# A change to a kernel

A Trainium2 kernel in Tile. Each change is traced through the code before it is run; then its result is given, and at the end why.

## The inputs

From the reference program:

~~~python
D_MODEL = 1024
BATCH = 1
SEQ = 1024
DEPTH = 1
CTX_LEN = 256
GRID_W = 64
D_MIX = D_MODEL
D_S5 = D_MIX // 2
S5_GROUP = 16
S5_GROUPS = D_S5 // S5_GROUP
S5_STATE = 64
D_GDN = D_MIX - D_S5
GDN_HEAD = 128
GDN_HEADS = D_GDN // GDN_HEAD
CHUNK = 64
CONV_K = 3
N_DIR = 2
P_IN = 2 * D_S5 + 4 * D_GDN + 2 * N_DIR * GDN_HEADS
DEEPNORM_ALPHA = (2.0 * DEPTH) ** 0.25
DEEPNORM_BETA = (8.0 * DEPTH) ** -0.25
LN_EPS = 1e-5
NORM_EPS = 1e-6
kernel_name = "hybrid_s5_gdn_prefix_dit_block"
_first_inputs = setup_inputs
_narrow_inputs = setup_inputs
~~~

The reference program's inputs, by name, type and shape:

~~~text
x: float32 [1, 1024, 1024]
c: float32 [1, 1024]
ctx: float32 [1, 256, 1024]
c_ctx: float32 [1024]
w_ada: float32 [1, 1024, 3072]
b_ada: float32 [1, 3072]
w_in: float32 [1, 1024, 3088]
s5_lambda_re: float32 [1, 2, 32, 64]
s5_lambda_im: float32 [1, 2, 32, 64]
s5_log_dt: float32 [1, 2, 32]
s5_b_re: float32 [1, 2, 32, 64, 16]
s5_b_im: float32 [1, 2, 32, 64, 16]
s5_c_re: float32 [1, 2, 32, 16, 64]
s5_c_im: float32 [1, 2, 32, 16, 64]
s5_d: float32 [1, 512]
w_glu: float32 [1, 512, 512]
b_glu: float32 [1, 512]
conv_w: float32 [1, 3, 3, 1536]
gdn_a_log: float32 [1, 2, 4]
gdn_dt_bias: float32 [1, 2, 4]
gdn_norm_w: float32 [1, 128]
w_out: float32 [1, 1024, 1024]
ln_g: float32 [1, 1024]
ln_b: float32 [1, 1024]
~~~

## The kernel

This version passes the check below. Parts that the changes do not touch are left out, as marked.

~~~python
import math
from contextlib import ExitStack
import concourse.bass as bass
import concourse.tile as tile
from concourse import mybir
from concourse.masks import make_identity
from concourse._compat import with_exitstack
F32 = mybir.dt.float32
F32R = mybir.dt.float32r
F16 = mybir.dt.float16
BF16 = mybir.dt.bfloat16
I32 = mybir.dt.int32
AF = mybir.ActivationFunctionType
ALU = mybir.AluOpType
AX = mybir.AxisListType
PSUM = bass.MemoryType.PSUM
P = 128
D = 1024
NK = D // P
LAT = 1024
CTX = 256
TOK = LAT + CTX
NG = 32
GC = 16
T8 = 8
NCH = LAT // T8
NCX = CTX // T8
NST = NCH + NCX
HEADS = 4
GW = 64
NT = TOK // P
GH = LAT // GW
MAGIC = 12582912.0
ALPHA = 2.0 ** 0.25
# ... lines 35 to 64 left out
):
    nc = tc.nc
    V, S, G, T, Q = nc.vector, nc.scalar, nc.gpsimd, nc.tensor, nc.sync
    per = ctx.enter_context(tc.tile_pool(name="per", bufs=1))
    pH, pW = ExitStack(), ExitStack()
    psA = pH.enter_context(tc.tile_pool(name="psA", bufs=4, space=PSUM))
    psW = pW.enter_context(tc.tile_pool(name="psW", bufs=2, space=PSUM, side="right"))
    def bankA(nm):
        return psA.tile([P, 512], F32, tag="acc", name=nm)
    def bankW(nm):
        return psW.tile([P, 512], F32, tag="w", name=nm)
    def bankE(nm):
        return psW.tile([P, 512], F32, tag="e", name=nm)
    def bc(ap, shape):
        return ap.to_broadcast(shape)
    ident = per.tile([P, P], F32, name="ident")
    make_identity(nc, ident)
    sel = per.tile([P, 2], F32, name="sel")
# ... lines 83 to 88 left out
    ones = per.tile([P, P], F32, name="ones")
    V.memset(ones, 1.0)
    id16 = per.tile([P, P], F16, name="id16")
    V.tensor_copy(id16, ident)
    idbf = per.tile([P, P], BF16, name="idbf")
    V.tensor_copy(idbf, ident)
    nid2k = per.tile([P, P], F16, name="nid2k")
    V.tensor_scalar(nid2k, ident, -2048.0, None, op0=ALU.mult)
    i1k = per.tile([P, P], F16, name="i1k")
    V.tensor_scalar(i1k, ident, 1024.0, None, op0=ALU.mult)
    tri = per.tile([P, 2, P], F32, name="tri")
    trir = per.tile([P, 2, P], F32R, name="trir")
    negm = per.tile([P, 2, P], BF16, name="negm")
    lvm = per.tile([P, 6, 2, 2, 64], BF16, name="lvm")
    bm2 = per.tile([P, P], F16, name="bm2")
    half = per.tile([P, 2, 7], F32, name="half")
    cond = per.tile([P, NK, 32], F32, name="cond")
    craw = per.tile([P, 2, NK], F32, name="craw")
    wba = per.tile([P, NK, 16], F32, name="wba")
    a8r = per.tile([P, NG, 2], F32, name="a8r")
    a8i = per.tile([P, NG, 2], F32, name="a8i")
    gam = per.tile([P, TOK // P, 16], F32, name="gam")
    cwt = per.tile([P, 12, 9], F32, name="cwt")
# ... lines 112 to 121 left out
    def quads(n):
        return [(i, min(4, n - i)) for i in range(0, n, 4)]
    def mm3(ps, lh, ll, rh, rl, first, last):
        T.matmul(ps, ll, rh, start=first, stop=False)
        T.matmul(ps, lh, rl, start=False, stop=False)
        return T.matmul(ps, lh, rh, start=False, stop=last)
    hp = pH.enter_context(tc.tile_pool(name="hp", bufs=1))
    pC = ExitStack()
    hc = pC.enter_context(tc.tile_pool(name="hc", bufs=1))
    wp = pW.enter_context(tc.tile_pool(name="wp", bufs=1, side="right"))
    ld = pW.enter_context(tc.tile_pool(name="ld", bufs=2, side="right"))
    cvp = pW.enter_context(tc.tile_pool(name="cvp", bufs=2, side="right"))
    pr = ExitStack()
    sp = pr.enter_context(tc.tile_pool(name="sp", bufs=1, side="right"))
    trs = sp.tile([P, 2, P], F32, tag="efv", name="trs", bufs=1)
    V.memset(tri, 1.0)
    V.memset(trs, 1.0)
    for t, i, base, cm, step in ((tri, 0, 0, -1, 1), (tri, 1, 0, 1, -1), (trs, 1, -1, -1, 1), (trs, 0, -1, 1, -1)):
# ... lines 140 to 150 left out
    def hblk(k, t0, tn):
        if t0 < LAT:
            return h_hi[k][:, t0:t0 + tn], h_lo[k][:, t0:t0 + tn]
        return c_hi[k][:, t0 - LAT:t0 - LAT + tn], c_lo[k][:, t0 - LAT:t0 - LAT + tn]
    def c5(shape, nm, tag):
        return cvp.tile(shape, F32, tag=tag, name=nm)
    def wslot(nm, dt=F32R):
        return wp.tile([P, 2048], dt, tag="w8", name=nm, bufs=2)
    def u4(nm, dt=F32, n=1024):
        return ld.tile([P, n], dt, tag="u4", name=nm, bufs=4)
    def wr4(nm):
        return ld.tile([P, 1024], F32, tag="wr", name=nm, bufs=2)
    s5 = {}
    def s5_lam():
        lnat = sp.tile([NG, 2, P], F32, name="lnat")
        dt = sp.tile([P, NG], F32, name="dt")
        for d in range(2):
            S.dma_start(lnat[:, 0, d * 64:(d + 1) * 64], lam_re[0, d])
            S.dma_start(lnat[:, 1, d * 64:(d + 1) * 64], lam_im[0, d])
            S.dma_start(dt[d * 64:(d + 1) * 64, :], log_dt[0, d:d + 1, :].to_broadcast([64, NG]))
        return lnat, dt
    def s5_lamT(lnat, dt):
        pl = bankW("pl")
        for i in range(2):
            T.transpose(pl[:, i * NG:(i + 1) * NG], lnat[:, i, :], ident[:NG, :NG])
        lam = sp.tile([P, 2, NG], F32, name="lam")
        V.tensor_copy(lam, pl[:, :2 * NG].rearrange("p (a b) -> p a b", a=2))
        s5.update(dt=dt, lam=lam, spk=sp.tile([P, 8, 336], F32, name="spk"))
    def s5_load():
        bn = []
        for i, src in enumerate((b_re, b_im)):
            for d in range(2):
                bn.append(ld.tile([NG, 1024], F32, tag="wr" if i == 0 else "u4", name=f"bn{i}{d}", bufs=4 if i else 2))
                Q.dma_start(bn[-1], src[0, d].rearrange("g p c -> g (p c)"))
        cnt = sp.tile([P, 2, 4, P], F32, tag="etc", name="cnt", bufs=2)
# ... lines 186 to 206 left out
    def s5_small():
        lr, li, dt = s5["lam"][:, 0, :], s5["lam"][:, 1, :], s5["dt"]
        ntmp = [0]
        def tmp():
            ntmp[0] += 1
            return sp.tile([P, NG], F32, tag="s5t", name=f"s5t{ntmp[0]}", bufs=14)
        def rnd(src, mul, add=0.0):
            o = tmp()
            if add:
                V.tensor_scalar(o, src, mul, add, op0=ALU.mult, op1=ALU.add)
                V.tensor_scalar(o, o, MAGIC, None, op0=ALU.add)
            else:
                V.tensor_scalar(o, src, mul, MAGIC, op0=ALU.mult, op1=ALU.add)
            V.tensor_scalar(o, o, -MAGIC, None, op0=ALU.add)
            return o
        def pexp(src):
# ... lines 223 to 228 left out
            ki = sp.tile([P, NG], I32, tag="s5i", name=f"s5i{ntmp[0]}", bufs=2)
# ... lines 230 to 241 left out
        mag = sp.tile([P, NG], F32, name="mag")
# ... lines 243 to 247 left out
        V.scalar_tensor_tensor(out=r, in0=kf, scalar=-1.5703125, in1=y, op0=ALU.mult, op1=ALU.add)
        V.scalar_tensor_tensor(out=r, in0=kf, scalar=-4.837512969970703125e-4, in1=r, op0=ALU.mult, op1=ALU.add)
        V.scalar_tensor_tensor(out=r, in0=kf, scalar=-7.54978995489188216e-8, in1=r, op0=ALU.mult, op1=ALU.add)
# ... lines 251 to 255 left out
        V.scalar_tensor_tensor(out=sn, in0=sn, scalar=-1.6666654611e-1, in1=z, op0=ALU.add, op1=ALU.mult)
        V.scalar_tensor_tensor(out=sn, in0=sn, scalar=1.0, in1=r, op0=ALU.add, op1=ALU.mult)
# ... lines 258 to 260 left out
        V.scalar_tensor_tensor(out=cs, in0=cs, scalar=4.166664568298827e-2, in1=z, op0=ALU.add, op1=ALU.mult)
        V.scalar_tensor_tensor(out=cs, in0=cs, scalar=-0.5, in1=z, op0=ALU.add, op1=ALU.mult)
        V.tensor_scalar(cs, cs, 1.0, None, op0=ALU.add)
        f4 = rnd(kf, 0.25, -0.375)
        q4 = tmp()
        V.scalar_tensor_tensor(out=q4, in0=f4, scalar=-4.0, in1=kf, op0=ALU.mult, op1=ALU.add)
        hb = rnd(q4, 0.5, -0.25)
        b0 = tmp()
        V.scalar_tensor_tensor(out=b0, in0=hb, scalar=-2.0, in1=q4, op0=ALU.mult, op1=ALU.add)
# ... lines 270 to 274 left out
        pw = sp.tile([P, 2, 9, NG], F32, name="pw")
# ... lines 276 to 282 left out
        V.tensor_tensor(t1, t1, t2, op=ALU.subtract)
# ... lines 284 to 302 left out
        V.tensor_tensor(t3, t3, t4, op=ALU.subtract)
        V.tensor_mul(wi, t3, den)
        m1 = sp.tile([P, NG, GC], F32, tag="efv", name="m1", bufs=1)
        def cmul(o0, x0, y0, n):
            yr = bc(pw[:, 0, y0:y0 + 1, :], [P, n, NG])
            yi = bc(pw[:, 1, y0:y0 + 1, :], [P, n, NG])
            xr, xi = pw[:, 0, x0:x0 + n, :], pw[:, 1, x0:x0 + n, :]
            u1 = m1.rearrange("p g c -> p (g c)")[:, :n * NG].rearrange("p (n g) -> p n g", n=n)
            V.tensor_mul(u1, xi, yi)
            V.tensor_mul(pw[:, 0, o0:o0 + n, :], xr, yr)
            V.tensor_tensor(pw[:, 0, o0:o0 + n, :], pw[:, 0, o0:o0 + n, :], u1, op=ALU.subtract)
            V.tensor_mul(u1, xi, yr)
            V.tensor_mul(pw[:, 1, o0:o0 + n, :], xr, yi)
            V.tensor_add(pw[:, 1, o0:o0 + n, :], pw[:, 1, o0:o0 + n, :], u1)
# ... lines 317 to 319 left out
        ep = sp.tile([P, 2, 8, NG], F32, name="ep")
# ... lines 321 to 331 left out
    def s5_mats():
        bn, cn, wr, wi, m1, ep, spk = (s5[n] for n in ("bn", "cn", "wr", "wi", "m1", "ep", "spk"))
        bt = sp.tile([P, 2, NG, GC], F32, tag="efc", name="bt", bufs=2)
# ... lines 335 to 352 left out
        def q4(t):
            return t.rearrange("p (q j) c -> p q j c", q=8)
# ... lines 355 to 360 left out
        V.tensor_tensor(bb[0], bb[0], mq, op=ALU.subtract)
# ... lines 362 to 365 left out
        s5.update(spk=spk, ep=ep)
    def cplx_chunk(cr, ci, pr, pi, conj, ch, tv, tg, E2):
        shp = [P, 4, 8, GC]
        cr, ci = bc(cr[:, :, None, :], shp), bc(ci[:, :, None, :], shp)
# ... lines 370 to 373 left out
        V.tensor_tensor(vr, cr, pr, op=ALU.mult)
        V.tensor_tensor(tv, ci, pi, op=ALU.mult)
        V.tensor_tensor(vr, vr, tv, op=ALU.add if conj else ALU.subtract)
# ... lines 377 to 419 left out
    def s5_inject():
        for q in range(8):
            ech = sp.tile([P, 4, 2, P], F32, tag="efc", name=f"e{q}", bufs=2)
            tv = sp.tile([P, 4, 8, GC], F32, tag="efv", name=f"e{q}v", bufs=1)
            tg = sp.tile([P, 4, 8, GC], F32, tag="efg", name=f"e{q}g", bufs=1)
# ... lines 425 to 427 left out
            et = sp.tile([P, 4, 2, P], F32, tag="etc", name=f"et{q}", bufs=2)
# ... lines 429 to 437 left out
    badd = per.tile([P, 16], F32, name="badd")
    brow = sp.tile([16, P], F32, name="brow")
# ... lines 440 to 464 left out
    def u_mm(hf, k):
        w = wu[hf, k // 2]
        for s in range(8):
            mm3(
                ups[hf][s // 2][:, (s % 2) * 256:(s % 2) * 256 + 256],
                h_hi[k][:, s:LAT:8], h_lo[k][:, s:LAT:8],
                w[:, 0, k % 2, :], w[:, 1, k % 2, :], k == 0 and s % 2 == 0, k == NK - 1 and s % 2 == 1,
            )
    pba = bankW("pba")
    for k in range(NK):
        xk = hp.tile([P, 8, P], F32, tag=f"hh{k}", name=f"xk{k}")
        xc = hc.tile([P, 2, P], F32, tag=f"ch{k}", name=f"xc{k}")
# ... lines 477 to 479 left out
        for i in range(2):
            if k < 4:
                w = hp.tile([P, NK, P], F32, tag=f"h{'hl'[i]}{4 + k}", name=f"wad{k}_{i}")
# ... lines 483 to 499 left out
        pas = ld.tile([P, 256], F32, tag="pas", name=f"pas{k}", bufs=1)
# ... lines 501 to 504 left out
        ss = ld.tile([P, 4], F32, tag="ss", name=f"ss{k}")
# ... lines 506 to 517 left out
        h_hi[k] = hp.tile([P, LAT], F32R, tag=f"hh{k}", name=f"h_hi{k}")
        V.tensor_copy(h_hi[k], raw[:, :LAT])
        h_lo[k] = hp.tile([P, LAT], F32R, tag=f"hl{k}", name=f"h_lo{k}")
        V.tensor_tensor(h_lo[k], raw[:, :LAT], h_hi[k].bitcast(F32), op=ALU.subtract)
        c_hi[k] = hc.tile([P, CTX], F32R, tag=f"ch{k}", name=f"c_hi{k}")
        V.tensor_copy(c_hi[k], raw[:, LAT:])
        c_lo[k] = hc.tile([P, CTX], F32R, tag=f"cl{k}", name=f"c_lo{k}")
# ... lines 525 to 538 left out
    def u_half(hf):
# ... lines 540 to 554 left out
        ucs = ld.tile([P, 2, 256], F32, tag="u4", name=f"ucs{hf}", bufs=4)
# ... lines 556 to 614 left out
    def recur(m0, m1):
        for m in range(m0, m1):
            prev, cur = ebuf[:, m - 1], ebuf[:, m]
            ta = rtp.tile([P, NG, 2], F32, tag="rta", name=f"rta{m}")
            tb = rtp.tile([P, NG, 2], F32, tag="rtb", name=f"rtb{m}")
            G.tensor_tensor(ta, prev, a8r, op=ALU.mult)
            G.tensor_tensor(tb, prev[:, :, ::-1], a8i, op=ALU.mult)
            G.tensor_tensor(ta, ta, cur, op=ALU.add)
            G.tensor_tensor(cur, ta, tb, op=ALU.add)
# ... lines 624 to 640 left out
    def conv_tile(typ, hd):
        t = typ * 4 + hd
        nm = "qkv"[typ] + str(hd)
# ... lines 644 to 648 left out
        for ps, t0, tn in pss:
# ... lines 650 to 694 left out
        kss = ld.tile([P, NT], F32, tag="kss", name=f"kss{hd}")
        for i0, n4 in quads(NT):
# ... lines 697 to 699 left out
            for j in range(n4):
                jk = ld.tile([P, P], F32, tag="jk", name=f"jk{hd}_{i0}_{j}", bufs=1)
# ... lines 702 to 710 left out
        kT = c5([P, NT, P], "kT" + nm, "kk")
# ... lines 712 to 717 left out
    def z_tile(grp, ct):
        nm = f"z{grp}{ct}"
        pss = proj((512 if grp == 0 else 2560) + ct * P, nm, False)
        so = c5([P, TOK], "cs" + nm, "kk")
        for ps, t0, tn in pss:
            S.activation(so[:, t0:t0 + tn], ps[:, :tn], AF.Silu)
        S.dma_start(d_z[grp, ct], so[:, :LAT])
# ... lines 725 to 727 left out
    d_y = tc.dram_tile([8, 2, P, 512], F32, name="d_y")
# ... lines 729 to 772 left out
    def split(dhi, dlo, src):
        S.activation(dhi, src, AF.Copy)
        V.tensor_tensor(dlo, src, dhi.bitcast(F32), op=ALU.subtract)
    def gate_stage():
        selb = ld.tile([P, P], F32, tag="jk", name="selb", bufs=1)
# ... lines 778 to 803 left out
    def glu_weights():
        for ct in range(4):
            wr_ = wr4(f"wgr{ct}")[:, :512].rearrange("p (k c) -> p k c", k=4)
            Q.dma_start(wr_, w_glu[0, :, ct * P:(ct + 1) * P].rearrange("(k p) c -> p k c", p=P))
            wgt = u4(f"wgt{ct}", F32R).rearrange("p (s k c) -> p s k c", s=2, k=4)
            split(wgt[:, 0], wgt[:, 1], wr_)
            wgts.append(wgt)
    def glu_stage():
        bgl = per.tile([P, 4], F32, name="bgl")
        Q.dma_start(bgl, b_glu[0].rearrange("(t p) -> p t", p=P))
        gh = [wslot(f"g_hi{h2}").rearrange("p (k f) -> p k f", k=4) for h2 in range(2)]
        gl_ = glp.tile([P, 4, LAT], F32R, name="g_lo")
# ... lines 816 to 843 left out
    def head(hd):
        for typ in (1, 2, 0):
            conv_tile(typ, hd)
# ... lines 847 to 867 left out
    gr = per.tile([P, 2, 8], F32, name="gr")
    Q.dma_start(gr[:, 0, :], a_log.rearrange("o d h -> o (d h)").to_broadcast([P, 8]))
    Q.dma_start(gr[:, 1, :], dt_bias.rearrange("o d h -> o (d h)").to_broadcast([P, 8]))
    nea = sp.tile([P, 8], F32, name="nea")
    S.activation(nea, gr[:, 0, :], AF.Exp)
    V.tensor_scalar(nea, nea, -1.0, None, op0=ALU.mult)
    def gt(nm):
        return per.tile([P, 2, NT, HEADS], F32, name=nm)
    def dview(off):
        return gam[:, :, off:off + 8].rearrange("p n (d h) -> p d n h", d=2)
    def v4(t):
        return t.rearrange("p d n h -> p d (n h)")
# ... lines 880 to 882 left out
    gtmp = ld.tile([P, 256], F32, tag="pas", name="gtmp", bufs=1)
    gtmq = ld.tile([P, P], F32, tag="jk", name="gtmq", bufs=1)
# ... lines 885 to 888 left out
        V.tensor_tensor(yb, ya, yb, op=ALU.min)
        S.activation(yb, yb, AF.Exp)
        V.tensor_scalar(yz, yb, 2.0, None, op0=ALU.add)
# ... lines 892 to 897 left out
        V.scalar_tensor_tensor(out=v4(yq), in0=v4(yq), scalar=1.0, in1=v4(yz), op0=ALU.add, op1=ALU.mult)
        V.tensor_scalar(ya, ya, 0.0, None, op0=ALU.max)
        V.scalar_tensor_tensor(out=v4(yq), in0=v4(yq), scalar=2.0, in1=v4(ya), op0=ALU.mult, op1=ALU.add)
# ... lines 901 to 913 left out
    ghi = per.tile([P, 2, NT, HEADS], F32R, name="ghi")
# ... lines 915 to 917 left out
    V.tensor_tensor(glo, gg, ghf, op=ALU.subtract)
    u_half(0)
    gx = per.tile([P, 2, 3, NT, HEADS], F32, name="gx")
# ... lines 921 to 931 left out
    grt = ld.tile([P, 256], F32, tag="pas", name="grt", bufs=1)
# ... lines 933 to 939 left out
    pidx = sp.tile([P, 1], I32, name="pidx")
    G.iota(pidx, pattern=[[0, 1]], base=0, channel_multiplier=1)
    bits = sp.tile([P, 7], I32, name="bits")
# ... lines 943 to 946 left out
    bid = sp.tile([P, 7], I32, name="bid")
    bidf = sp.tile([P, 7], F32, name="bidf")
# ... lines 949 to 951 left out
    colb = sp.tile([P, P], I32, name="colb")
    colf = sp.tile([P, P], F32, name="colf")
    G.iota(colb, pattern=[[1, 64], [0, 2]], base=0, channel_multiplier=0)
    V.tensor_copy(colf, colb)
    V.scalar_tensor_tensor(out=colf, in0=colf, scalar=bidf[:, 0:1], in1=ident, op0=ALU.is_equal, op1=ALU.subtract)
    V.tensor_scalar(bm2, colf, -1.0 / 2048, None, op0=ALU.mult)
    for l in range(1, 7):
        G.iota(colb, pattern=[[0, 2], [1, 64 >> l], [0, 1 << l]], base=0, channel_multiplier=0)
        V.tensor_copy(colf, colb)
        eq = sp.tile([P, P], F32, tag="eq", name=f"eq{l}")
# ... lines 962 to 967 left out
    phalf = per.tile([P, NT], F32, name="phalf")
    V.memset(phalf, 0.5)
    mhalf = per.tile([P, NT], F32, name="mhalf")
    V.memset(mhalf, -0.5)
    nwc = per.tile([P, 1], F32, name="nwc")
    Q.dma_start(nwc, norm_w.rearrange("o p -> p o"))
    rqs = per.tile([P, HEADS, 8], F32, name="rqs")
    pr.close()
    ep_ = ExitStack()
    epool = ep_.enter_context(tc.tile_pool(name="epool", bufs=1, side="right"))
    ebuf = epool.tile([P, NST, NG, 2], F32, name="ebuf")
    rtp = ep_.enter_context(tc.tile_pool(name="rtp", bufs=2, side="right"))
    e_stage(0)
    e_stage(1)
    TZ = (0, 0, 0, 0, 8)
    ORD = "z0 z1 z2 z3 y0 z4 y1 z5 y2 z6 w y3 z7 g"
    for hd in range(HEADS):
# ... lines 985 to 990 left out
    yp = pY.enter_context(tc.tile_pool(name="yp", bufs=4))
    def y4(nm):
        return yp.tile([P, 1024], F32, tag="y4", name=nm)
# ... lines 994 to 996 left out
    def g1():
        nonlocal gp, gt_, psT, rp
        gp = gps.enter_context(tc.tile_pool(name="gp", bufs=2))
        rp = gps.enter_context(tc.tile_pool(name="rp", bufs=1))
        gt_ = gts.enter_context(tc.tile_pool(name="gt", bufs=1))
        psT = gps.enter_context(tc.tile_pool(name="psT", bufs=1, space=PSUM))
    gp = gt_ = psT = rp = gs = None
    marks = {}
    for st in ORD.split():
        name, _, hold = st.partition(">")
        with ExitStack() as hx:
# ... lines 1008 to 1015 left out
            elif name == "g":
# ... lines 1017 to 1019 left out
                glp = pW.enter_context(tc.tile_pool(name="glp", bufs=1, side="right"))
                g1()
                glu_stage()
    ACTL = (1, 3, 5)
    QTB = 2
    PTB, QGB, WB = 6, 5, 6
    TB = dict(mg=1, dec=2, tt=2, t16=4, xz=4, mb=2, thi=4, tlo=4, r16=2, dl=2)
    def head_prep(hd):
        kT = gp.tile([P, NT, P], F32, tag="kT", name=f"kT_{hd}")
        qT = gp.tile([P, LAT], F32, tag="qT", name=f"qT_{hd}", bufs=QTB)
        Q.dma_start(kT.rearrange("p j f -> p (j f)"), d_qkv[1, hd])
        Q.dma_start(qT, d_qkv[0, hd, :, :LAT])
        return dict(kT=kT, qT=qT, rq=rqs[:, hd], zf={}, ks={}, pt={}, qg={})
    def head_prep2(hd, hs):
        kt = ge.tile([P, NT, P], F32, tag="kt", name=f"kt_{hd}", bufs=1)
        vt = gs.tile([P, NT, P], F32, tag="vt", name=f"vt_{hd}")
        Q.dma_start(kt.rearrange("p j f -> p (j f)"), d_kt[hd])
        Q.dma_start(vt.rearrange("p j f -> p (j f)"), d_qkv[2, hd])
        hs.update(kt=kt, vt=vt)
    def tbatch(hd, hs, cp, si):
        lat = cp < 4
        c0 = 2 * cp
        nm = f"{hd}_{cp}"
        kT, qT = hs["kT"], hs["qT"]
        def bank(n):
            return psT.tile([P, 512], F32, tag=f"t{si}", name=n + nm, bufs=1)
        def tl(shape, dt, tag, n):
            return gt_.tile(shape, dt, tag=tag, name=n + nm, bufs=TB[tag])
# ... lines 1048 to 1075 left out
        def pkv(o):
            return bc(pk[:, None, o:o + 256], [P, 2, 256]).rearrange("p d (c f) -> p d c f", c=2)
        V.scalar_tensor_tensor(out=tt, in0=pkv(0), scalar=2048.0, in1=dec, op0=ALU.mult, op1=ALU.mult)
# ... lines 1079 to 1081 left out
        if lat:
            pt = gp.tile([P, 2, 2, P], F32, tag="pt", name="pt" + nm, bufs=PTB)
# ... lines 1084 to 1104 left out
        def cols(v, b, hi):
            return v.rearrange("p (n two b) -> p n two b", two=2, b=b)[:, :, hi, :]
        def scat(t, b, gs, n):
            base = t
            return bass.AP(tensor=base.tensor, offset=base.offset, ap=[list(base.ap[0]), [gs + b, 2], [2 * b, n], [1, b]])
        pz = bank("pz")
        for u in range(4):
            T.matmul(pz[:, u * P:(u + 1) * P], zs[u], id16, start=True, stop=True)
        S.activation(xz[:, 0:4:2].rearrange("p d c f -> p d (c f)"), pz.rearrange("p (d f) -> p d f", d=2), AF.Copy)
        for l in range(1, 7):
# ... lines 1115 to 1117 left out
            for u in range(4):
                T.matmul(pp[:, u * 64:(u + 1) * 64], t16[:, u, :], cols(xs[u], b, u // 2), start=True, stop=True)
            V.tensor_tensor(
                scat(pad[:, 0, :], b, 256, 128 // b), pp[:, :256].rearrange("p (d n b) -> p d n b", d=2, b=b),
                lvm[:, l - 1].rearrange("p d c (n b) -> p d (c n) b", b=b), op=ALU.mult,
            )
            px = bank(f"px{l}_")
            on_act = l in ACTL
            xo = scat(xz[:, 0, 0], b, 512, 256 // b)
            if on_act:
                T.matmul(px, id16, xo, start=True, stop=False)
            for w, us in enumerate(((0, 1), (2, 3), (2, 3), (0, 1))):
                for i, u in enumerate(us):
                    o = px[:, (2 * w + i) * 64:(2 * w + i + 1) * 64]
                    if w % 2 == 0:
                        lt, rt = zs[u], cols(pad[:, u, :], b, u // 2)
                    else:
                        lt, rt = pad[:, u, :], cols(zs[u], b, 1 - u // 2)
                    T.matmul(o, lt, rt, start=not on_act, stop=not on_act or w == 3 and i == 1)
            pxv = px.rearrange("p (g n b) -> p g n b", g=2, b=b)
            if on_act:
                S.activation(xo, pxv, AF.Copy)
            else:
                V.tensor_tensor(xo, pxv, xo, op=ALU.add)
        prr = bank("pr")
        T.matmul(prr, id16, bc(nid2k[:, None, :], [P, 4, P]), start=True, stop=False)
        for u in range(4):
            T.matmul(prr[:, u * P:(u + 1) * P], thi[:, u, :], xs[u], start=False, stop=False)
        for u in range(4):
            T.matmul(prr[:, u * P:(u + 1) * P], tlo[:, u, :], xs[u], start=False, stop=(u == 3))
        r16 = tl([P, 4, P], F16, "r16", "r16")
        S.activation(r16.rearrange("p u f -> p (u f)"), prr, AF.Copy, scale=-0.5)
# ... lines 1150 to 1154 left out
        for u in range(4):
            T.matmul(
                pzz[:, u * P:(u + 1) * P], r16[:, u, :], dl[:, u, :], start=False, stop=False,
                skip_group_check=True,
            )
        for d in range(2):
# ... lines 1161 to 1164 left out
        def gqs():
            qg = gs.tile([P, 2, 2, P], F32, tag="qg", name="qg" + nm, bufs=QGB)
            for i in range(2):
                Q.dma_start(
                    qg[:, :, i, :], d_gr[c0 + i:c0 + i + 1, hd].to_broadcast([P, 2, P]),
                )
            qv = qT[:, c0 * P:(c0 + 2) * P].rearrange("p (o c f) -> p o c f", o=1, c=2)
            G.tensor_tensor(qg, qg, bc(qv, [P, 2, 2, P]), op=ALU.mult)
            hs["qg"][cp] = qg
        if lat and gs:
            gqs()
        def finish():
            if lat and cp not in hs["qg"]:
                gqs()
            kt = hs["kt"]
            zf = gs.tile([P, 2, 2, P], F32, tag="zf", name="zf" + nm, bufs=WB)
            S.activation(zf.rearrange("p d c f -> p (d c f)"), pzz, AF.Copy, scale=1.0 / 1024.0)
            ks = gs.tile([P, 2, 2, P], F32, tag="ks", name="ks" + nm, bufs=WB)
            G.tensor_tensor(
                ks, bc(kt[:, None, c0:c0 + 2, :], [P, 2, 2, P]), bc(gx[:, :, 1, c0:c0 + 2, hd, None], [P, 2, 2, P]),
                op=ALU.mult,
            )
            hs["zf"][cp], hs["ks"][cp] = zf, ks
        return finish
    def scan_head(hd, hs, hook=None):
        acc = gs.tile([P, 8, P], F32, tag="acc", name=f"acc{hd}")
        hs["acc"] = acc
        hs["oss"] = gs.tile([P, 8], F32, tag="oss", name=f"oss{hd}")
        seen = set()
        st = [None, None]
        order = [[8, 9] + list(range(8)), [9, 8] + list(range(7, -1, -1))]
        for step in range(10):
            for d in range(2):
                ch = order[d][step]
                cp, i = ch // 2, ch % 2
                nm = f"{hd}_{d}_{step}"
                s0 = st[d]
                rr = hs["vt"][:, ch, :]
                if s0 is not None:
                    p1_ = bankS("s1" + nm, f"a{d}")
                    T.matmul(p1_[:, :P], hs["kT"][:, ch, :], s0, start=True, stop=True)
                    rn = gs.tile([P, P], F32, tag="rr", name="rr" + nm, bufs=4)
                    V.scalar_tensor_tensor(
                        out=rn, in0=p1_[:, :P], scalar=ngx[:, d, ch, hd:hd + 1], in1=rr, op0=ALU.mult, op1=ALU.add,
                    )
                    rr = rn
                p2_ = bankS("s2" + nm, f"a{d}")
                T.matmul(p2_[:, :P], hs["zf"][cp][:, d, i, :], rr, start=True, stop=True)
                uu = gs.tile([P, P], F32, tag="uu", name="uu" + nm, bufs=6)
                S.activation(uu, p2_[:, :P], AF.Copy)
                if step < 9:
                    p3_ = bankS("s3" + nm, f"a{d}")
                    T.matmul(p3_[:, :P], hs["ks"][cp][:, d, i, :], uu, start=True, stop=True)
                    s1 = gs.tile([P, P], F32, tag="st", name="st" + nm, bufs=6)
                    if s0 is None:
                        V.tensor_copy(s1, p3_[:, :P])
                    else:
                        V.scalar_tensor_tensor(
                            out=s1, in0=s0, scalar=gx[:, d, 2, ch, hd:hd + 1], in1=p3_[:, :P],
                            op0=ALU.mult, op1=ALU.add,
                        )
                    st[d] = s1
                if ch < 8:
                    p4_ = bankS("s4" + nm, "o")
                    T.matmul(p4_[:, :P], hs["qg"][cp][:, d, i, :], s0, start=True, stop=False)
                    T.matmul(p4_[:, :P], hs["pt"][cp][:, d, i, :], uu, start=False, stop=True)
                    a = acc[:, ch, :]
                    if ch in seen:
                        V.tensor_tensor(a, p4_[:, :P], a, op=ALU.add)
                    else:
                        S.activation(a, p4_[:, :P], AF.Copy)
                        seen.add(ch)
            if hook:
                hook(step)
    def rms(hd, hs, sl):
        acc, oss = hs["acc"], hs["oss"]
        for i in range(*sl.indices(8)):
            jk = gs.tile([P, P], F32, tag="ojk", bufs=1, name=f"oj{hd}_{i}")
            S.activation(jk, acc[:, i, :], AF.Square, accum_out=oss[:, i:i + 1])
        n = len(range(*sl.indices(8)))
        V.scalar_tensor_tensor(
            out=oss[:, sl], in0=oss[:, sl], scalar=1.0 / P, in1=hs["rq"][:, sl], op0=ALU.mult, op1=ALU.add,
        )
        G.tensor_tensor(oss[:, sl], oss[:, sl], mhalf[:, :n], op=ALU.pow)
    def scaled_t(hd, hs, i, dst):
        on = gs.tile([P, P], F32, tag="on", name=f"on{hd}_{i}", bufs=4)
        V.tensor_scalar(on, hs["acc"][:, i, :], hs["oss"][:, i:i + 1], None, op0=ALU.mult)
        T.transpose(dst, on, ident)
    def gate_z(hd):
        zt = gs.tile([P, LAT], F32, tag="zt", name=f"zt{hd}", bufs=1)
        Q.dma_start(zt, d_z[1, hd])
        return zt
    def head_out(hd, hs):
        rms(hd, hs, slice(0, 8))
        zt = gate_z(hd)
        for h2 in range(2):
            po = bankS(f"po{hd}_{h2}", "f")
            for j in range(4):
                scaled_t(hd, hs, h2 * 4 + j, po[:, j * P:(j + 1) * P])
            zh = zt[:, h2 * 512:(h2 + 1) * 512]
            V.scalar_tensor_tensor(out=zh, in0=po, scalar=nwc, in1=zh, op0=ALU.mult, op1=ALU.mult)
        S.dma_start(d_mix[4 + hd], zt)
    def pair_out(hd, hs, zt, lo, hi):
        rms(hd, hs, slice(lo, hi + 1, hi - lo))
        po = bankS(f"po{hd}_{lo}", "f")
        for j, i in enumerate((lo, hi)):
            scaled_t(hd, hs, i, po[:, j * P:(j + 1) * P])
            zc = zt[:, i * P:(i + 1) * P]
            V.scalar_tensor_tensor(
                out=zc, in0=po[:, j * P:(j + 1) * P], scalar=nwc, in1=zc, op0=ALU.mult, op1=ALU.mult,
            )
            m7 = rp2.tile([P, 2, P], F32R, tag="m7", name=f"m7_{i}", bufs=4)
            split(m7[:, 0], m7[:, 1], zc)
            out_last(i, m7)
    wos = []
    def wo(k, part, sl):
        return wos[k // 4][:, part, k % 4, sl]
    def load_wo(g):
        gate = gp.tile([P, D], F32, tag="kT", name=f"gate{g}")
        Q.dma_start(gate, d_gate)
        for k in range(4 * g, 4 * g + 4):
            if not g:
                row = wr4(f"wor{k}")
                Q.dma_start(row, w_out[0, k * P:(k + 1) * P, :])
            for b in range(2):
                sl = slice(b * 512, (b + 1) * 512)
                if g:
                    wr_ = lp.tile([P, 512], F32, tag="m" + "hl"[b], name=f"wor{k}{b}", bufs=2)
# ... lines 1293 to 1295 left out
                (V if b else G).tensor_tensor(wr_, wr_, gate[:, sl], op=ALU.mult)
                split(wo(k, 0, sl), wo(k, 1, sl), wr_)
    yos = {}
    mixt = {}
    def half_tile(tag, nm, dt=F32):
        pool, nb_ = dict(pt=(gp, PTB), qg=(gs, QGB), ks=(gs, WB), zf=(gs, WB))[tag]
        return pool.tile([P, 512], dt, tag=tag, name=nm, bufs=nb_)
    YT = iter("pt pt ks zf qg ks zf pt ks zf qg ks zf pt ks zf".split())
    held = {}
    def load_mix(b, tk, nk):
        mh = lp.tile([P, 4, P], F32R, tag="mh", name=f"mh{tk}_{b}", bufs=2)
        ml = lp.tile([P, 4, P], F32R, tag="ml", name=f"ml{tk}_{b}", bufs=2)
        raw = ml[:, :nk].bitcast(F32)
        Q.dma_start(raw, d_mix[4 * b:4 * b + nk, :, tk * P:(tk + 1) * P].rearrange("k p t -> p k t"))
        split(mh[:, :nk], ml[:, :nk], raw)
        return mh, ml
    def part_out(tk, b):
        sl = slice(b * 512, (b + 1) * 512)
        if b == 0:
            xr = lp.tile([P, D], F32, tag="xr", name=f"xr{tk}", bufs=1)
            Q.dma_start(xr, x[0, tk * P:(tk + 1) * P, :])
            mixt[tk] = *load_mix(0, tk, 4), xr
        mh, ml, xr = mixt[tk]
        ps = bankS(f"poa{tk}_{b}", "f")
        for k in range(4):
            ins = mm3(ps, mh[:, k, :], ml[:, k, :], wo(k, 0, sl), wo(k, 1, sl), k == 0, k == 3)
        y1 = lp.tile([P, 512], F32, tag="y1", name=f"y1_{tk}_{b}", bufs=2)
        V.scalar_tensor_tensor(out=y1, in0=xr[:, sl], scalar=ALPHA, in1=ps, op0=ALU.mult, op1=ALU.add)
        S.dma_start(d_y[tk, b], y1)
    def out_first(tk, hold=False):
        mh, ml = load_mix(1, tk, 3)
        for b in range(2):
            sl = slice(b * 512, (b + 1) * 512)
            yo = yos[tk, b] = half_tile(next(YT), f"yo{tk}_{b}")
            Q.dma_start(yo, d_y[tk, b])
            ps = bankO(f"pout{tk}_{b}")
            for k in range(3):
                mm3(ps, mh[:, k, :], ml[:, k, :], wo(4 + k, 0, sl), wo(4 + k, 1, sl), k == 0, k == 2 and not hold)
            if hold:
                held[tk, b] = ps
            else:
                V.tensor_tensor(yo, ps, yo, op=ALU.add)
    def out_last(tk, m7):
        ts_ = slice(tk * P, (tk + 1) * P)
        st_ = lp.tile([P, 8], F32, tag="st_", name=f"st_{tk}", bufs=4)
        for b in range(2):
            sl = slice(b * 512, (b + 1) * 512)
            hb = held.get((tk, b))
            ps = hb if hb is not None else bankL(f"pou2{tk}_{b}")
            mm3(ps, m7[:, 0], m7[:, 1], wo(7, 0, sl), wo(7, 1, sl), hb is None, True)
            V.scalar_tensor_tensor(
                out=yos[tk, b], in0=ps, scalar=1.0, in1=yos[tk, b], op0=ALU.mult, op1=ALU.add,
                accum_out=st_[:, b:b + 1],
            )
        V.tensor_scalar(st_[:, 2:3], st_[:, 0:1], st_[:, 1:2], -1.0 / D, op0=ALU.add, op1=ALU.mult)
        xs = gp.tile([P, D], F32, tag="kT", name=f"xs{tk}")
        for b in range(2):
            S.activation(
                xs[:, b * 512:(b + 1) * 512], yos[tk, b], AF.Square, bias=st_[:, 2:3], accum_out=st_[:, 3 + b:4 + b],
            )
        V.tensor_scalar(st_[:, 5:6], st_[:, 3:4], st_[:, 4:5], 1.0 / D, op0=ALU.add, op1=ALU.mult)
        V.tensor_scalar(st_[:, 5:6], st_[:, 5:6], 1e-5, None, op0=ALU.add)
        G.tensor_tensor(st_[:, 6:7], st_[:, 5:6], mhalf[:, 0:1], op=ALU.pow)
        for b in range(2):
            sl = slice(b * 512, (b + 1) * 512)
            y = yos[tk, b]
            V.scalar_tensor_tensor(out=y, in0=y, scalar=st_[:, 2:3], in1=lngg[:, sl], op0=ALU.add, op1=ALU.mult)
            if b and tk in DVT:
                V.scalar_tensor_tensor(
                    out=y, in0=y, scalar=st_[:, 6:7], in1=lnbb[:, sl], op0=ALU.mult, op1=ALU.add,
                )
            else:
                S.activation(y, y, AF.Copy, scale=st_[:, 6:7])
                G.tensor_tensor(y, y, lnbb[:, sl], op=ALU.add)
            (S if b else Q).dma_start(out[0, ts_, sl], y)
    DVT = (1, 6, 0, 7)
    HOLD = False
    BL = lambda n, nm: bankO(nm)
    F0 = 2
    NS = 4
    CPS = (4, 0, 3, 1, 2)
    NPAD = 1
    pads = [None] * NPAD
    def mkpads(si):
        pads[si] = [gt_.tile([P, 4, P], F16, name=f"pad{si}_{l}") for l in range(6)]
        for pd_ in pads[si]:
            V.memset(pd_, 0.0)
    hs = {0: head_prep(0)}
# ... lines 1384 to 1386 left out
    wos.append(rp.tile([P, 2, 4, D], F32R, name="wo_a"))
    load_wo(0)
    pW.close()
    psS = gps.enter_context(tc.tile_pool(name="psS", bufs=1, space=PSUM, side="right"))
    gs = gps.enter_context(tc.tile_pool(name="gs", bufs=2, side="right"))
    ge = gps.enter_context(tc.tile_pool(name="ge", bufs=1, side="right"))
    lp = gps.enter_context(tc.tile_pool(name="lp", bufs=2, side="right"))
    def bankS(nm, tag):
        return psS.tile([P, 512], F32, tag=tag, name=nm)
    head_prep2(0, hs[0])
    for f in fin:
        f()
    nb = 0
    for hd in range(HEADS):
        if hd:
            hs[hd] = head_prep(hd)
            head_prep2(hd, hs[hd])
        for cp in CPS:
            if nb > 1:
                tbatch(hd, hs[hd], cp, nb % NS)()
            nb += 1
            if F0 <= nb < F0 + 16:
                part_out((nb - F0) // 2, (nb - F0) % 2)
        if hd < HEADS - 1:
            scan_head(hd, hs[hd])
            head_out(hd, hs[hd])
    gts.close()
    rp2 = rps.enter_context(tc.tile_pool(name="rp2", bufs=1))
    wos.append(rp2.tile([P, 2, 4, D], F32R, name="wo_b"))
    load_wo(1)
    nO = [0]
    def bankO(nm):
        nO[0] += 1
        return psT.tile([P, 512], F32, tag=f"t{nO[0] % 4}", name=nm, bufs=1)
    nL = [0]
    def bankL(nm):
        nL[0] += 1
        return BL(nL[0], nm)
    lngg = gs.tile([P, D], F32, tag="vt", name="lngg")
    lnbb = lp.tile([P, D], F32, tag="xr", name="lnbb", bufs=1)
    Q.dma_start(lngg, ln_g.to_broadcast([P, D]))
    Q.dma_start(lnbb, ln_b.to_broadcast([P, D]))
    h3 = hs[HEADS - 1]
    z3 = gate_z(HEADS - 1)
    def tail(step):
        if step == 4:
            for tk in (3, 4, 2, 5):
                out_first(tk)
        if step == 6:
            pair_out(HEADS - 1, h3, z3, 3, 4)
            for tk in (1, 6):
                out_first(tk)
        if step == 7:
            pair_out(HEADS - 1, h3, z3, 2, 5)
            for tk in (0, 7):
                out_first(tk, HOLD)
        if step == 8:
            pair_out(HEADS - 1, h3, z3, 1, 6)
        if step == 9:
            pair_out(HEADS - 1, h3, z3, 0, 7)
    scan_head(HEADS - 1, h3, tail)
# ... lines 1448 to 1451 left out
_INS = ['x', 'c', 'ctx', 'c_ctx', 'w_ada', 'b_ada', 'w_in', 's5_lambda_re', 's5_lambda_im', 's5_log_dt',
        's5_b_re', 's5_b_im', 's5_c_re', 's5_c_im', 's5_d', 'w_glu', 'b_glu', 'conv_w', 'gdn_a_log',
        'gdn_dt_bias', 'gdn_norm_w', 'w_out', 'ln_g', 'ln_b']
_OUTS = [((1, LAT, D), 'float32')]
def kernel(**inputs):
# ... lines 1457 to 1460 left out
    from concourse.bass_utils import run_bass_kernel_spmd as _run
    nc = _bacc.Bacc("TRN2", target_bir_lowering=False, num_devices=1)
    arrays, args = {}, []
    for name in _INS:
        a = _np.ascontiguousarray(inputs[name])
        arrays[f"in_{name}_dram"] = a
        args.append(nc.dram_tensor(f"in_{name}_dram", a.shape, _mybir.dt.from_np(a.dtype), kind="ExternalInput").ap())
    for i, (shape, dtype) in enumerate(_OUTS):
        dt = _mybir.dt.from_np(_np.dtype(dtype))
        args.append(nc.dram_tensor(f"out_{i}_dram", shape, dt, kind="ExternalOutput").ap())
# ... lines 1471 to 1476 left out
~~~

## The check

Each version is built for the chip and then run in the instruction-level simulator with its race detector on. The run must end, and the outputs must be finite and agree with the reference within bounds. A version can fail by a data race, a semaphore race, a deadlock, NaN or inf, wrong values, a read of memory that it has not written, or a refusal by the build. The simulator fills memory that was never written with NaN and refuses most reads of bytes that still belong to an earlier tile. Tile gives a tile its slot at its first write; tiles of one tag take their slots in the order in which the code first writes them, while other ready work may be reordered; a deadlock over slots is found when the kernel is built.

## Change 1, to the kernel above

~~~diff
--- before.py
+++ after.py
@@ -1133,7 +1133,9 @@
                         lt, rt = zs[u], cols(pad[:, u, :], b, u // 2)
                     else:
                         lt, rt = pad[:, u, :], cols(zs[u], b, 1 - u // 2)
-                    T.matmul(o, lt, rt, start=not on_act, stop=not on_act or w == 3 and i == 1)
+                    ins = T.matmul(o, lt, rt, start=not on_act, stop=not on_act or w == 3 and i == 1)
+            if gs:
+                fill(ins, RT)
             pxv = px.rearrange("p (g n b) -> p g n b", g=2, b=b)
             if on_act:
                 S.activation(xo, pxv, AF.Copy)
@@ -1186,7 +1188,7 @@
             )
             hs["zf"][cp], hs["ks"][cp] = zf, ks
         return finish
-    def scan_head(hd, hs, hook=None):
+    def scan_head(hd, hs, rate=0.0):
         acc = gs.tile([P, 8, P], F32, tag="acc", name=f"acc{hd}")
         hs["acc"] = acc
         hs["oss"] = gs.tile([P, 8], F32, tag="oss", name=f"oss{hd}")
@@ -1202,19 +1204,25 @@
                 rr = hs["vt"][:, ch, :]
                 if s0 is not None:
                     p1_ = bankS("s1" + nm, f"a{d}")
-                    T.matmul(p1_[:, :P], hs["kT"][:, ch, :], s0, start=True, stop=True)
+                    ins = T.matmul(p1_[:, :P], hs["kT"][:, ch, :], s0, start=True, stop=True)
+                    if d:
+                        fill(ins, rate)
                     rn = gs.tile([P, P], F32, tag="rr", name="rr" + nm, bufs=4)
                     V.scalar_tensor_tensor(
                         out=rn, in0=p1_[:, :P], scalar=ngx[:, d, ch, hd:hd + 1], in1=rr, op0=ALU.mult, op1=ALU.add,
                     )
                     rr = rn
                 p2_ = bankS("s2" + nm, f"a{d}")
-                T.matmul(p2_[:, :P], hs["zf"][cp][:, d, i, :], rr, start=True, stop=True)
+                ins = T.matmul(p2_[:, :P], hs["zf"][cp][:, d, i, :], rr, start=True, stop=True)
+                if d:
+                    fill(ins, rate)
                 uu = gs.tile([P, P], F32, tag="uu", name="uu" + nm, bufs=6)
                 S.activation(uu, p2_[:, :P], AF.Copy)
                 if step < 9:
                     p3_ = bankS("s3" + nm, f"a{d}")
-                    T.matmul(p3_[:, :P], hs["ks"][cp][:, d, i, :], uu, start=True, stop=True)
+                    ins = T.matmul(p3_[:, :P], hs["ks"][cp][:, d, i, :], uu, start=True, stop=True)
+                    if d:
+                        fill(ins, rate)
                     s1 = gs.tile([P, P], F32, tag="st", name="st" + nm, bufs=6)
                     if s0 is None:
                         V.tensor_copy(s1, p3_[:, :P])
@@ -1227,15 +1235,13 @@
                 if ch < 8:
                     p4_ = bankS("s4" + nm, "o")
                     T.matmul(p4_[:, :P], hs["qg"][cp][:, d, i, :], s0, start=True, stop=False)
-                    T.matmul(p4_[:, :P], hs["pt"][cp][:, d, i, :], uu, start=False, stop=True)
+                    ins = T.matmul(p4_[:, :P], hs["pt"][cp][:, d, i, :], uu, start=False, stop=True)
                     a = acc[:, ch, :]
                     if ch in seen:
                         V.tensor_tensor(a, p4_[:, :P], a, op=ALU.add)
                     else:
                         S.activation(a, p4_[:, :P], AF.Copy)
                         seen.add(ch)
-            if hook:
-                hook(step)
     def rms(hd, hs, sl):
         acc, oss = hs["acc"], hs["oss"]
         for i in range(*sl.indices(8)):
@@ -1275,7 +1281,7 @@
             )
             m7 = rp2.tile([P, 2, P], F32R, tag="m7", name=f"m7_{i}", bufs=4)
             split(m7[:, 0], m7[:, 1], zc)
-            out_last(i, m7)
+            out_tile(i, m7)
     wos = []
     def wo(k, part, sl):
         return wos[k // 4][:, part, k % 4, sl]
@@ -1301,7 +1307,6 @@
         pool, nb_ = dict(pt=(gp, PTB), qg=(gs, QGB), ks=(gs, WB), zf=(gs, WB))[tag]
         return pool.tile([P, 512], dt, tag=tag, name=nm, bufs=nb_)
     YT = iter("pt pt ks zf qg ks zf pt ks zf qg ks zf pt ks zf".split())
-    held = {}
     def load_mix(b, tk, nk):
         mh = lp.tile([P, 4, P], F32R, tag="mh", name=f"mh{tk}_{b}", bufs=2)
         ml = lp.tile([P, 4, P], F32R, tag="ml", name=f"ml{tk}_{b}", bufs=2)
@@ -1309,20 +1314,33 @@
         Q.dma_start(raw, d_mix[4 * b:4 * b + nk, :, tk * P:(tk + 1) * P].rearrange("k p t -> p k t"))
         split(mh[:, :nk], ml[:, :nk], raw)
         return mh, ml
-    def part_out(tk, b):
-        sl = slice(b * 512, (b + 1) * 512)
-        if b == 0:
+    def part_out():
+        for tk in range(8):
             xr = lp.tile([P, D], F32, tag="xr", name=f"xr{tk}", bufs=1)
             Q.dma_start(xr, x[0, tk * P:(tk + 1) * P, :])
-            mixt[tk] = *load_mix(0, tk, 4), xr
-        mh, ml, xr = mixt[tk]
-        ps = bankS(f"poa{tk}_{b}", "f")
-        for k in range(4):
-            ins = mm3(ps, mh[:, k, :], ml[:, k, :], wo(k, 0, sl), wo(k, 1, sl), k == 0, k == 3)
-        y1 = lp.tile([P, 512], F32, tag="y1", name=f"y1_{tk}_{b}", bufs=2)
-        V.scalar_tensor_tensor(out=y1, in0=xr[:, sl], scalar=ALPHA, in1=ps, op0=ALU.mult, op1=ALU.add)
-        S.dma_start(d_y[tk, b], y1)
-    def out_first(tk, hold=False):
+            mh, ml = load_mix(0, tk, 4)
+            for b in range(2):
+                sl = slice(b * 512, (b + 1) * 512)
+                ps = bankS(f"poa{tk}_{b}", "f")
+                for k in range(4):
+                    mm3(ps, mh[:, k, :], ml[:, k, :], wo(k, 0, sl), wo(k, 1, sl), k == 0, k == 3)
+                    if k < 3:
+                        yield
+                y1 = lp.tile([P, 512], F32, tag="y1", name=f"y1_{tk}_{b}", bufs=2)
+                V.scalar_tensor_tensor(out=y1, in0=xr[:, sl], scalar=ALPHA, in1=ps, op0=ALU.mult, op1=ALU.add)
+                S.dma_start(d_y[tk, b], y1)
+                yield
+    filler = part_out()
+    fl = [0.0]
+    def fill(ins, rate):
+        fl[0] += rate
+        while fl[0] >= 1.0:
+            fl[0] -= 1.0
+            with tc.issue_after(ins.ins):
+                next(filler, None)
+    def out_tile(tk, m7):
+        ts_ = slice(tk * P, (tk + 1) * P)
+        st_ = lp.tile([P, 8], F32, tag="st_", name=f"st_{tk}", bufs=4)
         mh, ml = load_mix(1, tk, 3)
         for b in range(2):
             sl = slice(b * 512, (b + 1) * 512)
@@ -1330,22 +1348,10 @@
             Q.dma_start(yo, d_y[tk, b])
             ps = bankO(f"pout{tk}_{b}")
             for k in range(3):
-                mm3(ps, mh[:, k, :], ml[:, k, :], wo(4 + k, 0, sl), wo(4 + k, 1, sl), k == 0, k == 2 and not hold)
-            if hold:
-                held[tk, b] = ps
-            else:
-                V.tensor_tensor(yo, ps, yo, op=ALU.add)
-    def out_last(tk, m7):
-        ts_ = slice(tk * P, (tk + 1) * P)
-        st_ = lp.tile([P, 8], F32, tag="st_", name=f"st_{tk}", bufs=4)
-        for b in range(2):
-            sl = slice(b * 512, (b + 1) * 512)
-            hb = held.get((tk, b))
-            ps = hb if hb is not None else bankL(f"pou2{tk}_{b}")
-            mm3(ps, m7[:, 0], m7[:, 1], wo(7, 0, sl), wo(7, 1, sl), hb is None, True)
+                mm3(ps, mh[:, k, :], ml[:, k, :], wo(4 + k, 0, sl), wo(4 + k, 1, sl), k == 0, False)
+            mm3(ps, m7[:, 0], m7[:, 1], wo(7, 0, sl), wo(7, 1, sl), False, True)
             V.scalar_tensor_tensor(
-                out=yos[tk, b], in0=ps, scalar=1.0, in1=yos[tk, b], op0=ALU.mult, op1=ALU.add,
-                accum_out=st_[:, b:b + 1],
+                out=yo, in0=ps, scalar=1.0, in1=yo, op0=ALU.mult, op1=ALU.add, accum_out=st_[:, b:b + 1],
             )
         V.tensor_scalar(st_[:, 2:3], st_[:, 0:1], st_[:, 1:2], -1.0 / D, op0=ALU.add, op1=ALU.mult)
         xs = gp.tile([P, D], F32, tag="kT", name=f"xs{tk}")
@@ -1369,9 +1375,7 @@
                 G.tensor_tensor(y, y, lnbb[:, sl], op=ALU.add)
             (S if b else Q).dma_start(out[0, ts_, sl], y)
     DVT = (1, 6, 0, 7)
-    HOLD = False
-    BL = lambda n, nm: bankO(nm)
-    F0 = 2
+    RT, RS = 0.45, 1.0
     NS = 4
     CPS = (4, 0, 3, 1, 2)
     NPAD = 1
@@ -1405,8 +1409,6 @@
             if nb > 1:
                 tbatch(hd, hs[hd], cp, nb % NS)()
             nb += 1
-            if F0 <= nb < F0 + 16:
-                part_out((nb - F0) // 2, (nb - F0) % 2)
         if hd < HEADS - 1:
             scan_head(hd, hs[hd])
             head_out(hd, hs[hd])
@@ -1418,33 +1420,17 @@
     def bankO(nm):
         nO[0] += 1
         return psT.tile([P, 512], F32, tag=f"t{nO[0] % 4}", name=nm, bufs=1)
-    nL = [0]
-    def bankL(nm):
-        nL[0] += 1
-        return BL(nL[0], nm)
     lngg = gs.tile([P, D], F32, tag="vt", name="lngg")
     lnbb = lp.tile([P, D], F32, tag="xr", name="lnbb", bufs=1)
     Q.dma_start(lngg, ln_g.to_broadcast([P, D]))
     Q.dma_start(lnbb, ln_b.to_broadcast([P, D]))
     h3 = hs[HEADS - 1]
     z3 = gate_z(HEADS - 1)
-    def tail(step):
-        if step == 4:
-            for tk in (3, 4, 2, 5):
-                out_first(tk)
-        if step == 6:
-            pair_out(HEADS - 1, h3, z3, 3, 4)
-            for tk in (1, 6):
-                out_first(tk)
-        if step == 7:
-            pair_out(HEADS - 1, h3, z3, 2, 5)
-            for tk in (0, 7):
-                out_first(tk, HOLD)
-        if step == 8:
-            pair_out(HEADS - 1, h3, z3, 1, 6)
-        if step == 9:
-            pair_out(HEADS - 1, h3, z3, 0, 7)
-    scan_head(HEADS - 1, h3, tail)
+    scan_head(HEADS - 1, h3, RS)
+    for _ in filler:
+        pass
+    for pair in ((3, 4), (2, 5), (1, 6), (0, 7)):
+        pair_out(HEADS - 1, h3, z3, *pair)
     if dbg:
         dbg(locals())
     rps.close()
~~~

### Trace

1. The diff in order.
- `tbatch`: the last level matmul is bound to `ins`; `if gs: fill(ins, RT)` once per level `l`.
- `scan_head`: `hook` becomes `rate`; `fill(ins, rate)` follows the p1, p2 and p3 matmuls when `d` is 1; the hook call goes.
- `pair_out`: calls `out_tile(i, m7)`.
- `held` is removed.
- `part_out` becomes a generator over tk 0..7: tags `xr` (bufs=1), `mh`, `ml`, `y1`, PSUM tag `f`, DRAM `d_y`; `filler`, `fl` and `fill` are new, using `tc.issue_after(ins.ins)`.
- `out_first` and `out_last` merge into `out_tile`: one PSUM group over k 4..7.
- Constants: `HOLD`, `BL`, `F0` go; `RT, RS = 0.45, 1.0`.
- Head loop: the direct `part_out` calls go.
- Tail: `bankL` and `tail` go; `scan_head(HEADS - 1, h3, RS)`, a drain of `filler`, then four `pair_out` calls. `lngg` (tag `vt`) and `lnbb` (tag `xr`) stay before the last scan.

2. Names. `fill` and `filler` are defined before `hs = {0: head_prep(0)}`, so every `tbatch` call finds them. In `tbatch`, `gs` is the enclosing pool; the parameter `gs` of `scat` shadows it only inside `scat`. The pool is `None` until after `pW.close()`, so the batches made before that do not fill. `mm3` still returns an instruction, not used by the generator. No undefined name appears in the printed lines.

3. Merged `out_tile`. The k=0 `mm3` has first true, so `ps` starts with `T.matmul(ps, ll, rh, start=True...)`; k 1 and 2 continue, and the wo(7) call has first False and last True. It is one accumulation group in one bank, and `bankO` rotates t0..t3, each bufs=1. The Trainium skill's PSUM page says a first matmul with the clearing flag followed by ones without it accumulates. The sum is right: y1 carries ALPHA*x plus channels 0..3, this group adds 4..7, and `out=yo, in0=ps, in1=yo` adds both. `st_` columns 0 and 1 are written by `accum_out` before their read. This place is sound in value.

4. How many generator steps exist? Per (tk, b): k=0, 1, 2 yield after the matmuls, and the k=3 trip goes on to y1, the DMA and a final yield. That is 4 steps, so 8*2*4 = 64 calls of `next` finish all the work.

5. How many are consumed before the tail? The loop has 4*5 = 20 turns; nb=0 and nb=1 skip `tbatch`, leaving 18 calls. Each has l = 1..6, so 108 fills at 0.45 = 48.6, giving 48 calls of `next`. `scan_head(hd, hs[hd])` for heads 0..2 uses the default rate 0.0: `fl[0] += 0` and the remainder is always below 1, so nothing is taken. Even if the two early batches filled too, the total would be 120*0.45 = 54, still below 64.

6. Where does the generator stand after 48? 48/4 = 12 groups, that is tk 0..5 with both b. The 48th call wrote y1 for tk=5, b=1 and yielded. The 49th call is the one that creates `xr6` and issues its DMA from x. That call comes from inside `scan_head(3)`, where rate is 1.0 and each fill makes one call.

7. What is done between? `lnbb = lp.tile([P, D], F32, tag="xr", name="lnbb", bufs=1)` followed by `Q.dma_start(lnbb, ln_b.to_broadcast([P, D]))`. So the writing order in tag `xr` is xr0..xr5, lnbb, xr6, xr7, with one slot. In the version before, `part_out` ran at nb 2..17, so all eight xr tiles were written and read before lnbb; here two of them come after.

8. When is the slot given back by lnbb? Its readers are in `out_tile`: `in1=lnbb[:, sl]` for b=1 of tk in DVT, and `G.tensor_tensor(y, y, lnbb[:, sl], op=ALU.add)` otherwise, for all eight tk. The last pair is `pair_out(..., 0, 7)`. xr6 cannot have the slot until those reads are done.

9. Can those reads be done without xr6? For tk=7, y is `yos[7, b]`, loaded by `Q.dma_start(yo, d_y[tk, b])`. `d_y[7, b]` is written by `S.dma_start(d_y[tk, b], y1)` in the generator, and that y1 is computed from `xr[:, sl]` of xr7. xr7 takes its slot after xr6, and xr6 waits for lnbb. The same chain holds for tk=6 in `pair_out(..., 1, 6)`. The cycle is: xr6 waits for the release of lnbb; the release waits for the lnbb reads of tk 6 and 7; those wait for d_y[6] and d_y[7]; those wait for xr6 and xr7. Could reordering of ready work break it? Tiles of one tag are first written in code order, so lnbb cannot move behind xr7, and bufs=1 leaves no second slot. Draining `for _ in filler` after the scan only traces more code; it does not change the order in the tag.

10. PSUM tag `f`, bufs=1, across `head_out`. After head 0: 18*0.45 = 8.1, 8 calls, a group boundary. After head 1: 48*0.45 = 21.6, 21 calls, one step into poa2_1. `head_out(1)` then writes `po1_0` under the same tag while poa2_1 needs three more steps that are traced later and tied behind matmuls of head 2. After head 2: 78*0.45 = 35.1, 35 calls, again inside a group. This may be resolved by scheduling later matmuls ahead or may itself block; the left-out parts of tbatch leave that open. It would be the same kind of failure.

11. Remaining data sources. The generator reads `wo(k, ...)` for k 0..3, filled by `load_wo(0)` before the head loop, and `d_mix` 0..3, whose writer lies in the left-out glu lines; the earlier code read the same channels at a similar point. `xs` takes tag `kT` of gp after the scan's readers; `lngg` takes a `vt` slot, bufs=2, which head 2's finished vt frees. No second fault is met there.

12. Weighing. The merged accumulation and the new names close. The xr slot cycle exists on every schedule, since 48 of 64 steps precede lnbb and 16 follow, and it is met when slots are assigned at build, before any value is computed. The forecast is a deadlock over the single `xr` slot, with tag `f` as a possible earlier meeting of the same kind.

Verdict before the run: it deadlocks (chance of passing: 3 in 100).

### Result

The version deadlocked.

~~~text
DeadlockException: Deadlock detected!
Tile xr6_10850 (needed by I-10851, InstDMACopy from kernel.py::1320) is waiting for a slot of tag 'xr' of pool 'lp' (bufs=1); all of that tag's slots are held by lnbb_10833.
Tile ml3_1_11222 (needed by I-11223, InstDMACopy from kernel.py::1314) is waiting for a slot of tag 'ml' of pool 'lp' (bufs=2); all of that tag's slots are held by ml6_0_10853, ml7_0_10972.
Tile poa6_1_10901 (needed by I-10902, InstMatmult from kernel.py::125) is waiting for a slot of tag 'f' of pool 'psS' (bufs=1); all of that tag's slots are held by poa6_0_10857.
Tile on3_1_11467 (needed by I-11468, InstTensorScalarPtr from kernel.py::1257) is waiting for a slot of tag 'on' of pool 'gs' (bufs=4); all of that tag's slots are held by on3_2_11340, on3_3_11213, on3_4_11273, on3_5_11400.
If the tiles on a line above must be live at the same time, raise bufs= for their tag or give some of them another tag.
  line 1457, in kernel: with _tile.TileContext(nc, schedule_with_timeline_sim=True) as tc:
~~~

## Trying a fix

Steps 6 to 9 found it: `lnbb_10833` holds the one `xr` slot of `lp` while `xr6_10850` waits. The waits of `poa6_1` on `f`, `ml3_1` on `ml` and `on3_1` on `on` follow from that. The repair must write `lnbb` after `xr7`, without more space.

~~~diff
--- before.py
+++ after.py
@@ -1422,7 +1422,5 @@
         return psT.tile([P, 512], F32, tag=f"t{nO[0] % 4}", name=nm, bufs=1)
     lngg = gs.tile([P, D], F32, tag="vt", name="lngg")
-    lnbb = lp.tile([P, D], F32, tag="xr", name="lnbb", bufs=1)
     Q.dma_start(lngg, ln_g.to_broadcast([P, D]))
-    Q.dma_start(lnbb, ln_b.to_broadcast([P, D]))
     h3 = hs[HEADS - 1]
     z3 = gate_z(HEADS - 1)
@@ -1430,4 +1428,6 @@
     for _ in filler:
         pass
+    lnbb = lp.tile([P, D], F32, tag="xr", name="lnbb", bufs=1)
+    Q.dma_start(lnbb, ln_b.to_broadcast([P, D]))
     for pair in ((3, 4), (2, 5), (1, 6), (0, 7)):
         pair_out(HEADS - 1, h3, z3, *pair)
~~~

The order in `xr` becomes xr0 to xr7, then `lnbb`, and its first reader is traced later, in `out_tile`. The last scan offers 9 + 10 + 9 = 28 calls for the 16 steps left. No space is added. `poa6_0` held `f`, so the earlier `po` tiles of step 10 already got their slots. The 16 `yo` tiles fit their tags: 4 pt, 5 ks, 5 zf, 2 qg. A hidden fault in the merged tail remains the main risk, a modest one. Chance of passing: 88 in 100.

The patched version passed the check.

The run confirms that writing `lnbb` after `xr7` removes the cycle and that the check finds no second fault behind it; the patched version was not run on a chip. It cures the fault and keeps the generator and the merged tail. What it gives up is the early load of `lnbb`, now behind the reads of `xr7`. "The repair must write `lnbb` after `xr7`" is too strong: a slot outside `xr` breaks the cycle too.

## Why change 1 failed

The rule that decides it is the stated Tile rule that tiles of one tag are first written in code order. With one slot in `xr`, a tile that is written between others of the tag must be released without any help from the later ones.

Before the change, the same `lnbb` line was protected because all 16 `part_out` calls ran at nb 2 to 17, ahead of it.

On a chip. The build stops while the instructions are being ordered, so no program exists and nothing reaches a chip.

The trace in hindsight. The trace's forecast was right, and steps 5 to 9 decide it.

Step 9 is false where it says that draining "only traces more code". `scan_head` for the last head makes 2 + 8*3 + 2 = 28 fills at rate 1.0, more than the 16 calls left, so `for _ in filler` traces nothing.

Step 10's doubt about tag `f` is settled: the patched version keeps the same interleaving of `poa2_1` and `po1_0`, and it builds and passes. The writer of `d_mix` 0 to 3 in step 11 lies in left-out lines; the pass shows no fault there.

To carry over. When work is turned into a generator advanced at a rate, count how many advances precede each later allocation in a tag it uses; a tile placed in a one-slot tag before an advance that first writes another tile of that tag deadlocks if its readers depend on that later tile.
